# Expert hidden-activation transposes on TensorE moved to float32r operands through shared-address views

A Trainium2 kernel in raw Bass, reviewed for correctness before it was run.

## The reference

~~~python
import jax, jax.numpy as jnp
from jax import lax
import numpy as np
D_MODEL = 1024
BATCH = 1
SEQ = 256
DEPTH = 2
EPS = 1e-6
HEAD_DIM = 64
ROPE_THETA = 10000.0
BLOCK = 128
SWA_HEADS = 8
SWA_KV_HEADS = 2
SWA_WINDOW = BLOCK
DSA_HEADS = 8
DSA_KV_HEADS = 2
IDX_HEADS = 4
IDX_DIM = 64
DSA_TOPK = 256
RET_HEADS = 4
RET_KEY_DIM = 64
RET_VAL_DIM = 128
RET_CHUNK = 128
POOL_WINDOWS = (2, 4, 8, 16)
POOL_GROUP_DIM = 128
N_BRANCH = 4
BRANCH_WIDTH = 512
MEM_LEN = 256
X_HEADS = 4
X_HEAD_DIM = D_MODEL // X_HEADS
D_FF = (7 * D_MODEL) // 2
N_EXPERTS = 8
TOP_K = 2
IN_SIZES = (
    SWA_HEADS * HEAD_DIM, SWA_KV_HEADS * HEAD_DIM, SWA_KV_HEADS * HEAD_DIM,
    DSA_HEADS * HEAD_DIM, DSA_KV_HEADS * HEAD_DIM, DSA_KV_HEADS * HEAD_DIM,
    IDX_HEADS * IDX_DIM, IDX_DIM, IDX_HEADS,
    RET_HEADS * RET_KEY_DIM, RET_HEADS * RET_KEY_DIM, RET_HEADS * RET_VAL_DIM, RET_HEADS * RET_VAL_DIM,
    len(POOL_WINDOWS) * POOL_GROUP_DIM,
    N_BRANCH * D_MODEL,
)
D_IN = sum(IN_SIZES)
kernel_name = "hybrid_gated_parallel_mixer_block"
def rms_norm(x, g):
    xf = x.astype(jnp.float32)
    y = xf * lax.rsqrt(jnp.mean(xf * xf, axis=-1, keepdims=True) + EPS)
    return (y * g.astype(jnp.float32)).astype(x.dtype)
def rope_tables(positions):
    inv = 1.0 / (ROPE_THETA ** (jnp.arange(0, HEAD_DIM, 2, dtype=jnp.float32) / HEAD_DIM))
    ang = positions.astype(jnp.float32)[..., None] * inv
    return jnp.cos(ang)[:, :, None, :], jnp.sin(ang)[:, :, None, :]
def apply_rope(x, cos, sin):
    x1, x2 = jnp.split(x.astype(jnp.float32), 2, axis=-1)
    return jnp.concatenate([x1 * cos - x2 * sin, x2 * cos + x1 * sin], axis=-1).astype(x.dtype)
def sliding_window_attention(q, k, v, sink):
    B, T, Hq, Dh = q.shape
    Hkv = k.shape[2]
    G = Hq // Hkv
    nb = T // BLOCK
    qb = q.reshape(B, nb, BLOCK, Hkv, G, Dh)
    kb = k.reshape(B, nb, BLOCK, Hkv, Dh)
    vb = v.reshape(B, nb, BLOCK, Hkv, Dh)
    prev = lambda z: jnp.concatenate([jnp.zeros_like(z[:, :1]), z[:, :-1]], axis=1)
    kw = jnp.concatenate([prev(kb), kb], axis=2)
    vw = jnp.concatenate([prev(vb), vb], axis=2)
    s = jnp.einsum("bnqhgd,bnkhd->bnhgqk", qb, kw).astype(jnp.float32) * (Dh ** -0.5)
    qi = jnp.arange(BLOCK)[:, None] + BLOCK
    ki = jnp.arange(2 * BLOCK)[None, :]
    rel = qi - ki
    band = (rel >= 0) & (rel < SWA_WINDOW)
    blk = jnp.arange(nb)[:, None, None]
    mask = band[None] & ((blk > 0) | (ki >= BLOCK)[None])
    s = jnp.where(mask[None, :, None, None], s, -jnp.inf)
    sk = sink.astype(jnp.float32).reshape(Hkv, G)[None, None, :, :, None, None]
    m = jnp.maximum(jnp.max(s, axis=-1, keepdims=True), sk)
    p = jnp.exp(s - m)
    p = p / (jnp.sum(p, axis=-1, keepdims=True) + jnp.exp(sk - m))
    o = jnp.einsum("bnhgqk,bnkhd->bnqhgd", p.astype(v.dtype), vw)
    return o.reshape(B, T, Hq * Dh)
def dsa_attention(q, k, v, q_idx, k_idx, w_idx):
    B, T, Hq, Dh = q.shape
    Hkv = k.shape[2]
    G = Hq // Hkv
    nb = T // BLOCK
    n_sel = min(DSA_TOPK, T // 4)
    to_blocks = lambda z: jnp.moveaxis(z.reshape(B, nb, BLOCK, *z.shape[2:]), 1, 0)
    gather = jax.vmap(lambda table, idx: table[idx])
    key_pos = jnp.arange(T)
    def one_block(args):
        q_b, qi_b, wi_b, start = args
        t = start + jnp.arange(BLOCK)
        logits = jnp.einsum("bqhd,bsd->bqhs", qi_b, k_idx).astype(jnp.float32) * (IDX_DIM ** -0.5)
        score = jnp.einsum("bqhs,bqh->bqs", jax.nn.relu(logits), wi_b.astype(jnp.float32))
        causal = key_pos[None, :] <= t[:, None]
        score = jnp.where(causal[None], score, -jnp.inf)
        _, idx = lax.top_k(score, n_sel)
        valid = idx <= t[None, :, None]
        k_sel = gather(k, idx)
        v_sel = gather(v, idx)
        qg = q_b.reshape(B, BLOCK, Hkv, G, Dh)
        s = jnp.einsum("bqhgd,bqkhd->bqhgk", qg, k_sel).astype(jnp.float32) * (Dh ** -0.5)
        s = jnp.where(valid[:, :, None, None, :], s, -jnp.inf)
        p = jax.nn.softmax(s, axis=-1)
        o = jnp.einsum("bqhgk,bqkhd->bqhgd", p.astype(v.dtype), v_sel)
        return o.reshape(B, BLOCK, Hq * Dh)
    starts = jnp.arange(nb, dtype=jnp.int32) * BLOCK
    out = lax.map(one_block, (to_blocks(q), to_blocks(q_idx), to_blocks(w_idx), starts))
    return jnp.moveaxis(out, 0, 1).reshape(B, T, Hq * Dh)
def retention(q, k, v, g):
    B, T, H, Dk = q.shape
    Dv = v.shape[-1]
    C = RET_CHUNK
    nc = T // C
    f32 = jnp.float32
    log_gamma = jnp.log1p(-(2.0 ** (-5.0 - jnp.arange(H, dtype=f32))))
    pos = jnp.arange(C, dtype=f32)
    rel = pos[:, None] - pos[None, :]
    decay = jnp.where(rel >= 0, jnp.exp(log_gamma[:, None, None] * jnp.maximum(rel, 0.0)), 0.0)
    q_decay = jnp.exp(log_gamma[:, None] * (pos + 1.0))[None, :, :, None]
    k_decay = jnp.exp(log_gamma[:, None] * (C - 1.0 - pos))[None, :, :, None]
    chunk_decay = jnp.exp(log_gamma * C)[None, :, None, None]
    to_chunks = lambda z: z.astype(f32).reshape(B, nc, C, H, z.shape[-1]).transpose(1, 0, 3, 2, 4)
    qc, kc, vc = to_chunks(q), to_chunks(k * (Dk ** -0.5)), to_chunks(v)
    def step(state, inp):
        qb, kb, vb = inp
        inner = jnp.einsum("bhnm,bhmv->bhnv", jnp.einsum("bhnd,bhmd->bhnm", qb, kb) * decay, vb)
        cross = jnp.einsum("bhnd,bhdv->bhnv", qb, state) * q_decay
        state = state * chunk_decay + jnp.einsum("bhmd,bhmv->bhdv", kb * k_decay, vb)
        return state, inner + cross
    state0 = jnp.zeros((B, H, Dk, Dv), f32)
    _, out = lax.scan(step, state0, (qc, kc, vc))
    out = out.transpose(1, 0, 3, 2, 4).reshape(B, T, H, Dv)
    out = out * lax.rsqrt(jnp.mean(out * out, axis=-1, keepdims=True) + EPS)
    return (jax.nn.silu(g.astype(f32)) * out.reshape(B, T, H * Dv)).astype(v.dtype)
def multiscale_pool(u, pool_w, pool_scale):
    B, T, _ = u.shape
    G = len(POOL_WINDOWS)
    uf = u.astype(jnp.float32).reshape(B, T, G, POOL_GROUP_DIM)
    csum = jnp.cumsum(uf, axis=1)
    t = jnp.arange(T)
    pooled = []
    for gi, w in enumerate(POOL_WINDOWS):
        c = csum[:, :, gi]
        lag = jnp.pad(c, ((0, 0), (w, 0), (0, 0)))[:, :T]
        cnt = jnp.minimum(t + 1, w).astype(jnp.float32)[None, :, None]
        pooled.append((c - lag) / cnt)
    pooled = jnp.stack(pooled, axis=2)
    y = jnp.einsum("btgc,gcd->btgd", pooled - uf, pool_w.astype(jnp.float32))
    return (y.reshape(B, T, G * POOL_GROUP_DIM) * pool_scale.astype(jnp.float32)).astype(u.dtype)
def token_mixer(h, cos, sin, w_in, sink, w_branch, w_out, pool_w, pool_scale):
    B, T, _ = h.shape
    proj = h @ w_in
    splits = np.cumsum(IN_SIZES)[:-1].tolist()
    (a_q, a_k, a_v, b_q, b_k, b_v, i_q, i_k, i_w,
     r_q, r_k, r_v, r_g, p_u, gates) = jnp.split(proj, splits, axis=-1)
    heads = lambda z, n: z.reshape(B, T, n, -1)
    rope = lambda z: apply_rope(z, cos, sin)
    o_a = sliding_window_attention(rope(heads(a_q, SWA_HEADS)), rope(heads(a_k, SWA_KV_HEADS)),
                                   heads(a_v, SWA_KV_HEADS), sink)
    o_b = dsa_attention(rope(heads(b_q, DSA_HEADS)), rope(heads(b_k, DSA_KV_HEADS)),
                        heads(b_v, DSA_KV_HEADS), rope(heads(i_q, IDX_HEADS)),
                        rope(i_k[:, :, None, :])[:, :, 0], i_w * (IDX_HEADS ** -0.5))
    o_c = retention(rope(heads(r_q, RET_HEADS)), rope(heads(r_k, RET_HEADS)),
                    heads(r_v, RET_HEADS), r_g)
    o_d = multiscale_pool(p_u, pool_w, pool_scale)
    branches = jnp.stack([o_a, o_b, o_c, o_d], axis=2)
    up = jnp.einsum("btnc,ncd->btnd", branches, w_branch)
    gate = jax.nn.sigmoid(gates.reshape(B, T, N_BRANCH, D_MODEL).astype(jnp.float32)).astype(h.dtype)
    merged = jnp.sum(gate * up, axis=2)
    return merged @ w_out
def memory_cross_attention(h, m, w_xq, w_xkv, w_xo):
    B, T, _ = h.shape
    M = m.shape[1]
    q = (h @ w_xq).reshape(B, T, X_HEADS, X_HEAD_DIM)
    k, v = jnp.split(m @ w_xkv, 2, axis=-1)
    k = k.reshape(B, M, X_HEADS, X_HEAD_DIM)
    v = v.reshape(B, M, X_HEADS, X_HEAD_DIM)
    s = jnp.einsum("bthd,bmhd->bhtm", q, k).astype(jnp.float32) * (X_HEAD_DIM ** -0.5)
    p = jax.nn.softmax(s, axis=-1)
    o = jnp.einsum("bhtm,bmhd->bthd", p.astype(v.dtype), v).reshape(B, T, X_HEADS * X_HEAD_DIM)
    return o @ w_xo
def swiglu(h, w_gu, w_down):
    g, u = jnp.split(h @ w_gu, 2, axis=-1)
    return (jax.nn.silu(g) * u) @ w_down
def moe_ffn(h, router_w, w_gu, w_down):
    logits = (h @ router_w).astype(jnp.float32)
    top_val, top_idx = lax.top_k(logits, TOP_K)
    top_w = jax.nn.softmax(top_val, axis=-1)
    gate = jnp.sum(jax.nn.one_hot(top_idx, N_EXPERTS, dtype=jnp.float32) * top_w[..., None], axis=-2)
    gate = gate.astype(h.dtype)
    out = jnp.zeros_like(h)
    for e in range(N_EXPERTS):
        out = out + gate[..., e:e + 1] * swiglu(h, w_gu[e], w_down[e])
    return out
def setup_inputs(seed: int = 0) -> dict:
    key = jax.random.key(seed)
    ks = jax.random.split(key, 24)
    f32 = jnp.float32
    n_dense = (DEPTH + 1) // 2
    n_moe = DEPTH // 2
    n_pool = len(POOL_WINDOWS)
    xw = X_HEADS * X_HEAD_DIM
    def dense(k, shape, fan_in):
        return jax.random.normal(k, shape, f32) * (fan_in ** -0.5)
    def gain(k, shape, scale=0.02):
        return 1.0 + scale * jax.random.normal(k, shape, f32)
    return {
        "x": jax.random.normal(ks[0], (BATCH, SEQ, D_MODEL), f32),
        "mem": jax.random.normal(ks[1], (BATCH, MEM_LEN, D_MODEL), f32),
        "positions": jnp.arange(SEQ, dtype=jnp.int32)[None, :]
        + jax.random.randint(ks[2], (BATCH, 1), 0, 1024, dtype=jnp.int32),
        "norm_mix": gain(ks[3], (DEPTH, D_MODEL)),
        "w_in": dense(ks[4], (DEPTH, D_MODEL, D_IN), D_MODEL),
        "attn_sink": 0.5 * jax.random.normal(ks[5], (DEPTH, SWA_HEADS), f32),
        "w_branch": dense(ks[6], (DEPTH, N_BRANCH, BRANCH_WIDTH, D_MODEL), BRANCH_WIDTH),
        "w_out": dense(ks[7], (DEPTH, D_MODEL, D_MODEL), D_MODEL),
        "pool_w": dense(ks[8], (DEPTH, n_pool, POOL_GROUP_DIM, POOL_GROUP_DIM), POOL_GROUP_DIM),
        "pool_scale": gain(ks[9], (DEPTH, n_pool * POOL_GROUP_DIM), 0.1),
        "norm_cross": gain(ks[10], (DEPTH, D_MODEL)),
        "norm_mem": gain(ks[11], (DEPTH, D_MODEL)),
        "w_xq": dense(ks[12], (DEPTH, D_MODEL, xw), D_MODEL),
        "w_xkv": dense(ks[13], (DEPTH, D_MODEL, 2 * xw), D_MODEL),
        "w_xo": dense(ks[14], (DEPTH, xw, D_MODEL), xw),
        "norm_ffn": gain(ks[15], (DEPTH, D_MODEL)),
        "dense_w_gu": dense(ks[16], (n_dense, D_MODEL, 2 * D_FF), D_MODEL),
        "dense_w_down": dense(ks[17], (n_dense, D_FF, D_MODEL), D_FF),
        "router_w": dense(ks[18], (n_moe, D_MODEL, N_EXPERTS), D_MODEL),
        "moe_w_gu": dense(ks[19], (n_moe, N_EXPERTS, D_MODEL, 2 * D_FF), D_MODEL),
        "moe_w_down": dense(ks[20], (n_moe, N_EXPERTS, D_FF, D_MODEL), D_FF),
        "norm_final": gain(ks[21], (D_MODEL,)),
    }
def reference(x, mem, positions, norm_mix, w_in, attn_sink, w_branch, w_out, pool_w, pool_scale,
              norm_cross, norm_mem, w_xq, w_xkv, w_xo, norm_ffn, dense_w_gu, dense_w_down,
              router_w, moe_w_gu, moe_w_down, norm_final):
    cos, sin = rope_tables(positions)
    for layer in range(DEPTH):
        h = rms_norm(x, norm_mix[layer])
        x = x + token_mixer(h, cos, sin, w_in[layer], attn_sink[layer], w_branch[layer],
                            w_out[layer], pool_w[layer], pool_scale[layer])
        h = rms_norm(x, norm_cross[layer])
        m = rms_norm(mem, norm_mem[layer])
        x = x + memory_cross_attention(h, m, w_xq[layer], w_xkv[layer], w_xo[layer])
        h = rms_norm(x, norm_ffn[layer])
        if layer % 2 == 0:
            x = x + swiglu(h, dense_w_gu[layer // 2], dense_w_down[layer // 2])
        else:
            x = x + moe_ffn(h, router_w[layer // 2], moe_w_gu[layer // 2], moe_w_down[layer // 2])
    return rms_norm(x, norm_final)
_drawn_inputs = setup_inputs
def setup_inputs(seed=0):
    import zlib
    import numpy as np
    out = dict(_drawn_inputs(seed))
    spreads = {}
    factors = {'attn_sink': 4.372, 'norm_cross': 2.667, 'norm_final': 2.747}
    for name, (base, spread) in spreads.items():
        noise = np.random.default_rng([zlib.crc32(name.encode()), seed]).standard_normal(out[name].shape)
        drawn = base * np.exp(spread * noise) if base else spread * noise
        out[name] = __import__('jax').numpy.asarray(drawn.astype(out[name].dtype))
    for name, factor in factors.items():
        out[name] = (out[name] * factor).astype(out[name].dtype)
    return out
~~~

## The kernel before

This version passed the check below.

Parts that the change does not touch are left out, as marked.

~~~python
import math
from contextlib import ExitStack
import numpy as np
import concourse.bass as bass
from concourse import mybir
F32 = mybir.dt.float32
F32R = mybir.dt.float32r
I32 = mybir.dt.int32
U32 = mybir.dt.uint32
ALU = mybir.AluOpType
ACT = mybir.ActivationFunctionType
AX = mybir.AxisListType
P = 128
EPS = 1e-6
ROPE_THETA = 10000.0
HEAD_DIM = 64
N_SEL = 64
NEG = -1.0e30
TAKEN = -3.0e38
TWO_PI = 2.0 * math.pi
PI2_A = 6.28125
PI2_B = 4059 / 2.0 ** 21
PI2_C = TWO_PI - PI2_A - PI2_B
TRIG_DECAY = 4
TRIG_SINES = 8
TRIG_REDUCED = 19
ROUTE_MEMBER = 9
ROUTE_DIFF = 12
NO_SLOT = 1000.0
SLOTS = 6
CYCLE = 6
LEAD = 5
EXPERT_LO = 6
LOW_LEAD = 4
UNIT = 512
XUNITS = 4
XW = [1024, 1024, 1024, 512]
class Chunk:
    def __init__(self, name, ktiles, n, parity):
        self.name, self.ktiles, self.n, self.parity = name, ktiles, n, parity
        self.blocks = ktiles // 4
        self.numbers = [None] * self.blocks
def plan_chunks():
    spec = [("pu", 8, 512), ("idx", 8, 324), ("bq", 8, 512), ("kv", 8, 512), ("aq", 8, 512),
            ("rqk", 8, 512), ("rv", 8, 512), ("rg", 8, 512)]
    for branch in "DCAB":
        for half in range(2):
            spec += [(f"gate{branch}{half}", 8, 512), (f"up{branch}{half}", 4, 512)]
    spec += [(name, 8, 512) for name in ("xkv0", "out0", "out1", "xkv1", "xq0", "xq1", "xkv2", "xkv3", "xo0", "xo1")]
    chunks = [Chunk(name, kt, n, i % 2) for i, (name, kt, n) in enumerate(spec)]
    by_name = {c.name: c for c in chunks}
    order = []
    for c in chunks:
        if c.name in ("pu", "xo0"):
            pair = by_name["idx" if c.name == "pu" else "xo1"]
            order += [(c, 0), (pair, 0), (c, 1), (pair, 1)]
        elif c.name not in ("idx", "xo1"):
            order += [(c, i) for i in range(c.blocks)]
    for n, (c, i) in enumerate(order):
        c.numbers[i] = n
    return chunks, order
def plan_dense(units):
    order = [("g", 0, 0), ("u", 0, 0), ("g", 0, 1), ("u", 0, 1)]
    for u in range(1, units):
        order += [(w, u, i) for w in "gu" for i in range(2)] + [("d", u - 1, i) for i in range(2)]
    return order + [("d", units - 1, i) for i in range(2)]
class Signal:
    def __init__(self, sem, steps):
        self.sem, self.steps = sem, list(steps)
    def at(self, turn, step):
        return turn * len(self.steps) + (self.steps.index(step) + 1)
GROUPS = ["a0", "a1", "b0", "b1"]
def plan_job():
    order = [(w, 0, i) for w in "gu" for i in range(pieces(0))]
    for v in range(1, XUNITS):
        order += [(w, v, i) for w in "gu" for i in range(pieces(v))] + [("d", v - 1, i) for i in range(pieces(v - 1))]
    return order + [("d", XUNITS - 1, i) for i in range(pieces(XUNITS - 1))]
def pieces(v):
    return XW[v] // 256
def small_uses(layer):
    uses = ["h0", "h1", "h2", "h3"]
    if layer == 0:
        uses += ["w0", "w1", "w2", "w3"]
    uses += ["pool0", "pool1", "pooly0", "pooly1", "tr_idx0", "tr_idx1",
             "tr_bq0", "tr_bq1", "lg0a", "lg0b", "tr_kv0", "tr_kv1", "lg1a", "lg1b", "tr_aq0", "tr_aq1",
             "tr_rqk0", "tr_rqk1", "s_a0_0", "s_a0_1", "st0", "st1", "st2", "st3",
             "p_a0_0", "p_a0_1", "ro0", "ro1", "o_a0", "s_a1_0", "s_a1_1", "s_a1_2", "s_a1_3",
             "p_a1_0", "p_a1_1", "p_a1_2", "p_a1_3", "o_a1", "tC0", "tC1", "s_b0_0", "s_b0_1", "tA0", "tA1",
             "p_b0_0", "p_b0_1", "o_b0", "s_b1_0", "s_b1_1", "s_b1_2", "s_b1_3",
             "p_b1_0", "p_b1_1", "p_b1_2", "p_b1_3", "o_b1", "tB0", "tB1",
             "m0", "m1", "m2", "m3", "xk0", "xk1", "c0", "c1", "c2", "c3", "xk2", "xk3", "xq0", "xq1",
             "xs00", "xs10", "xq2", "xq3", "xp00", "xp10", "xs01", "xs11", "xo00", "xo10", "xt0", "xt1",
             "xp01", "xp11", "xo01", "xo11", "xt2", "xt3", "f0", "f1", "f2", "f3"]
    return uses
def build(nc, x_in, mem_in, positions, norm_mix, w_in, attn_sink, w_branch, w_out, pool_w, pool_scale,
          norm_cross, norm_mem, w_xq, w_xkv, w_xo, norm_ffn, dense_w_gu, dense_w_down, router_w,
          moe_w_gu, moe_w_down, norm_final, out):
    DEPTH, D = norm_mix.shape
    T = x_in.shape[1]
    NT = T // P
    KD = D // P
    E, F = moe_w_down.shape[1], moe_w_down.shape[2]
    UNITS = F // UNIT
    JOBS_MAX = E + 3
    assert NT == 2 and KD == 8 and UNITS == 7 and E == 8 and DEPTH == 2
    CHUNKS, ORDER = plan_chunks()
    CH = {c.name: c for c in CHUNKS}
    DENSE = plan_dense(UNITS)
    JOB = plan_job()
    UNIT_BLOCKS = 6
    MIX_BLOCKS = len(ORDER)
    FFN_BLOCKS = UNITS * UNIT_BLOCKS
    LAYER_BLOCKS = MIX_BLOCKS + FFN_BLOCKS
    assert len(DENSE) == FFN_BLOCKS and sum(XW) == F and 2 * max(XW) <= 4 * UNIT
    assert len(JOB) % CYCLE == 0 and len(JOB) % EXPERT_LO == 0
    assert MIX_BLOCKS % CYCLE == 0 and FFN_BLOCKS % CYCLE == 0 and CYCLE == SLOTS
    SMALL = [small_uses(layer) for layer in range(DEPTH)]
    small_bank = [{name: i % 4 for i, name in enumerate(uses)} for uses in SMALL]
    ctx = ExitStack()
    with ctx:
        def sb(name, shape, dt=F32):
            return ctx.enter_context(nc.sbuf_tensor(name, shape, dt))
        def sb_shared(name, shape, low_name, low_shape):
            with nc.sbuf_tensor(name, shape, F32) as plain:
                pass
            return plain, sb(low_name, low_shape, F32R)
        def sem(name):
            return ctx.enter_context(nc.semaphore(name))
        x = sb("x", [P, NT, D])
        tok = sb("tok", [P, NT, D])
        memT, expert_lo0 = sb_shared("memT", [P, KD, T], "expert_lo0", [P, 4 * UNIT])
        stat0 = sb("stat0", [P, 2, 8, T], F32R)
        stat1 = sb("stat1", [P, 2, 8, T], F32R)
        raw, low_in_place = sb_shared("raw", [P, SLOTS, 4, UNIT], "low_in_place", [P, SLOTS, 4, UNIT])
        w_hi = sb("w_hi", [P, SLOTS, 4, UNIT], F32R)
        rvg, expert_lo1 = sb_shared("rvg", [P, 2, NT, 512], "expert_lo1", [P, 4 * UNIT])
        pu_rv = rvg[:, 0, :, :]
        rg = rvg[:, 1, :, :]
        v_ab = sb("v_ab", [P, NT, 2, 128])
        o_buf, expert_lo2 = sb_shared("o_buf", [P, 2, NT, 512], "expert_lo2", [P, 4 * UNIT])
        heads_t, expert_lo3 = sb_shared("heads_t", [P, 17, T], "expert_lo3", [P, 17 * T])
        area, area_low = sb_shared("area", [P, 4096], "area_low", [P, 4096])
        area_a, area_b = area[:, 0:2048], area[:, 2048:4096]
        expert_lo4 = area_low[:, 1024:3072]
        gate = sb("gate", [P, NT, 512])
        roped = gate
        work = sb("work", [P, T])
        sel_mask = sb("sel_mask", [P, P + T])
        ident = sb("ident", [P, P])
        shapes, expert_lo5 = sb_shared("shapes", [P, 2112], "expert_lo5", [P, 2112])
        decay = shapes[:, 0:1024].rearrange("p (h n) -> p h n", h=4)
        pool_m0 = shapes[:, 1024:1600].rearrange("p (g n) -> p g n", g=4)
        mask_a, mask_c = shapes[:, 1600:1856], shapes[:, 1856:2112]
        pool_m1 = sb("pool_m1", [P, 4, P])
        cos2 = sb("cos2", [P, NT, 64])
        sin1 = sb("sin1", [P, NT, 32])
        nsin1 = sb("nsin1", [P, NT, 32])
        gains = sb("gains", [P, 72])
        pw = o_buf[:, 0, 0, :].rearrange("p (g n) -> p g n", g=4)
        sink_sb = sb("sink_sb", [P, DEPTH, 8])
        rw = sb("rw", [P, KD, 8])
        pos_i = sb("pos_i", [P, NT], I32)
        pos_f = sb("pos_f", [P, NT])
        eps_sb = sb("eps_sb", [P, 1])
        ones, triu, slots_iota = pool_m1[:, 0, :], pool_m1[:, 1, :], pool_m1[:, 2, :]
        ss = sb("ss", [P, NT])
        rt = sb("rt", [P, NT])
        rs_mix = sb("rs_mix", [P, NT])
        rs_cross = sb("rs_cross", [P, NT])
        rs_ffn = sb("rs_ffn", [P, NT])
        rs_mem = sb("rs_mem", [P, NT])
        iw = sb("iw", [P, NT, 4])
        smx = sb("smx", [P, 8])
        sm = sb("sm", [P, 8])
        snm = sb("snm", [P, 8])
        sds = sb("sds", [P, 8])
        ses = sb("ses", [P, 8])
        ssum = sb("ssum", [P, 8])
        sinv = sb("sinv", [P, 8])
        top8 = sb("top8", [P, 8])
        rss = sb("rss", [P, NT, 4])
        rrt = sb("rrt", [P, NT, 4])
        rrs = sb("rrs", [P, NT, 4])
        def view(area, lo, *shape):
            n = int(np.prod(shape))
            names = "abcd"[:len(shape)]
            pat = f"p ({' '.join(names)}) -> p {' '.join(names)}"
            return area[:, lo:lo + n].rearrange(pat, **dict(zip(names, shape)))
        scores = view(area_a, 0, 8, T)
        rope1 = view(area_a, 0, NT, 512)
        rope2 = view(area_a, 1024, NT, 512)
        probs_t = view(area_b, 0, 16, P)
        pooled_t = view(area_b, 0, 4, T)
        relu_sb = view(area_b, 1024, 4, T)
        q_tok = view(area_b, 0, NT, D)
        k_tok = view(area_a, 0, NT, D)
        v_tok = o_buf[:, :, :, :].rearrange("p a t n -> p (a t n)").rearrange("p (t n) -> p t n", t=NT)
        decayed = tok[:, :, :].rearrange("p t d -> p (t d)")[:, 0:1536].rearrange("p (h n) -> p h n", h=4)
        x_probs_t = view(area_b, 0, NT, 8, P)
        xs_scores = view(area_a, 0, NT, 4, T)
        mem_junk = view(heads_t[:, :, :].rearrange("p a t -> p (a t)"), 0, NT, D)
        kT_x = heads_t[:, 0:8, :]
        qT_x = heads_t[:, 8:16, :]
        merged = tok
        hid = view(area_a, 0, NT, 512)
        silu_g = view(area_b, 0, NT, 512)
        flat_heads = heads_t[:, :, :].rearrange("p a t -> p (a t)")
        y_sb = view(flat_heads, 2048, D)
        pick = view(flat_heads, 3072, NT, P)
        wpick = view(flat_heads, 3328, NT, P)
        wpick_t = view(flat_heads, 3584, NT, P)
        rt_area = view(flat_heads, 3840, 512)
        final_gain = gate[:, :, :].rearrange("p t n -> p (t n)")
        rt_diff, rt_exp = rt_area[:, 132:134], rt_area[:, 134:136]
        x_hid = area_a[:, 0:1024]
        x_silu = area_b[:, 1024:2048]
        feed_t = view(area_b, 0, KD, T)
        expert_lo_bufs = [expert_lo0, expert_lo1, expert_lo3, expert_lo2, expert_lo4, expert_lo5]
        slot_of = sb("slot_of", [P, NT, JOBS_MAX + 1])
        gate_of = sb("gate_of", [P, NT, JOBS_MAX + 1])
        route_i = sb("route_i", [P, 4], I32)
        gain_rows = area_b[0:72, 1024:1024 + P]
        ang = view(area_b, 0, NT, 32)
        turns_f = view(area_b, 64, NT, 32)
        turns_i = area_b[:, 128:192].bitcast(I32).rearrange("p (a b) -> p a b", a=NT)
        red = view(area_b, 192, NT, 32)
        red2 = view(area_b, 256, NT, 32)
        over = view(area_b, 320, NT, 32)
        inv_freq = view(area_b, 384, 32)
        bank = [ctx.enter_context(nc.psum_tensor(f"bank{i}", [P, 512], F32)) for i in range(8)]
        def acc(c, t):
            return bank[2 * c.parity + t]
        def small(layer, name):
            return bank[4 + small_bank[layer][name]]
        x_landed = sem("x_landed")
        gains_landed = sem("gains_landed")
        mem_landed = sem("mem_landed")
        inputs_landed = sem("inputs_landed")
        pool_w_landed = sem("pool_w_landed")
        final_landed = sem("final_landed")
        stored = sem("stored")
        raw_landed = [sem(f"raw_landed{i}") for i in range(SLOTS)]
        kv_landed = [sem(f"kv_landed{i}") for i in range(2)]
        hi_done = sem("hi_done")
        lo_done = sem("lo_done")
        block_used = sem("block_used")
        small_full = Signal(sem("small_full"), [f"{l} {s}" for l in range(DEPTH) for s in SMALL[l]])
        bank_free = [Signal(sem(f"bank_free{b}"), [f"{l} {s}" for l in range(DEPTH) for s in SMALL[l] if small_bank[l][s] == b])
                     for b in range(4)]
        acc_free = [Signal(sem(f"acc_free{q}"), [c.name for c in CHUNKS if c.parity == q and c.name not in ("bq", "aq", "rqk")]) for q in range(2)]
        consts_ready = sem("consts_ready")
        const_step = sem("const_step")
        trig_step = sem("trig_step")
        trig_dve = sem("trig_dve")
        setup_full = sem("setup_full")
        setup_free = sem("setup_free")
        norm_names = ["mix", "cross", "ffn"]
        norm_act = Signal(sem("norm_act"), [f"{n} {s}" for n in norm_names for s in ("sq", "root")])
        norm_dve = Signal(sem("norm_dve"), [f"{n} {s}" for n in norm_names for s in ("sq", "inv")])
        mem_act = Signal(sem("mem_act"), ["sq", "root"])
        mem_dve = Signal(sem("mem_dve"), ["sq", "inv"])
        tokens_act = sem("tokens_act")
        ends_act = Signal(sem("ends_act"), ["sq", "root"])
        ends_dve = Signal(sem("ends_dve"), ["added", "sq", "inv"])
        final_rows = sem("final_rows")
        act_hi = Signal(sem("act_hi"), [f"h{i}" for i in range(4)] + ["pooly0", "pooly1", "tC0", "tC1", "tA0", "tA1",
                                        "tB0", "tB1", "mem low", "mem high", "m0", "m1", "m2", "m3"]
                        + [f"c{i}" for i in range(4)] + [f"xt{i}" for i in range(4)] + [f"f{i}" for i in range(4)])
        mem_split = Signal(sem("mem_split"), ["low", "high"])
        mem_turned = Signal(sem("mem_turned"), ["w0", "w1", "w2", "w3"])
        ROPE_CHUNKS = ["idx", "bq", "kv", "aq", "rqk"]
        rope_mult = Signal(sem("rope_mult"), [f"{c}{t}" for c in ROPE_CHUNKS for t in range(NT)])
        rope_add = Signal(sem("rope_add"), [f"{c}{t}" for c in ROPE_CHUNKS for t in range(NT)])
        weigh = Signal(sem("weigh"), [f"{t} head{h}" for t in range(NT) for h in range(4)])
        rank = Signal(sem("rank"), [f"{t} {s}" for t in range(NT) for s in
                                    ["causal"] + [f"{w}{i}" for i in range(8) for w in ("top", "take")] + ["left", "mask"]])
        rank_alone = sem("rank_alone")
        wait_alone = sem("wait_alone")
        soft_dve = {g: Signal(sem(f"soft_dve_{g}"), ["max", "sunk", "shift", "sink shift", "total", "inv"]
                              if g[0] == "a" else ["max", "shift", "inv"]) for g in GROUPS}
        soft_act = {g: Signal(sem(f"soft_act_{g}"), ["exp"] + (["sink exp"] if g[0] == "a" else [])) for g in GROUPS}
        ret_act = Signal(sem("ret_act"), ["squares", "root"])
        ret_dve = Signal(sem("ret_dve"), ["inv"])
        up_added = Signal(sem("up_added"), [f"{b}{h}" for b in "CAB" for h in range(2)])
        xsoft_dve = Signal(sem("xsoft_dve"), [f"{s}{i}" for i in range(2) for s in ("max", "shift", "inv")])
        dense_tr = Signal(sem("dense_tr"), ["tr"])
        dense_silu = Signal(sem("dense_silu"), ["silu"])
        dense_hid = Signal(sem("dense_hid"), ["hid"])
        dense_hi = Signal(sem("dense_hi"), ["hi"])
        dense_lo = Signal(sem("dense_lo"), ["lo"])
        dense_acc = Signal(sem("dense_acc"), ["half0", "half1"])
        ffn_tr = Signal(sem("ffn_tr"), ["tr"])
        ffn_silu = Signal(sem("ffn_silu"), ["silu"])
        ffn_hid = Signal(sem("ffn_hid"), ["hid"])
        ffn_hi = Signal(sem("ffn_hi"), ["hi"])
        ffn_lo = Signal(sem("ffn_lo"), ["lo"])
        y_copied = Signal(sem("y_copied"), ["y"])
        pick_ready = Signal(sem("pick_ready"), ["pick"])
        weight_ready = Signal(sem("weight_ready"), ["weighted"])
        gather_full = Signal(sem("gather_full"), ["low", "high"])
        gather_hi = Signal(sem("gather_hi"), ["low", "high"])
        gather_lo = Signal(sem("gather_lo"), ["low", "high"])
        picks_full = Signal(sem("picks_full"), ["picks"])
        picks_copied = Signal(sem("picks_copied"), ["picks"])
# ... lines 305 to 333 left out
        PLANNED = ([(0, c, i) for c, i in ORDER] + [("dense", step, None) for step in DENSE]
                   + [(1, c, i) for c, i in ORDER])
        EXPERTS_BASE = LAYER_6 + MIX_6
# ... lines 337 to 477 left out
        def _(gp):
# ... lines 479 to 482 left out
            def settle():
                gp.wait_ge(const_step, made[0])
            step(gp.memset(ident[:, :], 0.0))
            step(gp.memset(eps_sb[:, :], EPS))
            settle()
            step(gp.affine_select(out=ident[:, :], in_=ident[:, :], compare_op=ALU.not_equal, fill=1.0, base=0,
                                  pattern=[[-1, P]], channel_multiplier=1))
            settle()
# ... lines 491 to 516 left out
            for g in range(4):
                for m in (pool_m0, pool_m1):
                    step(gp.tensor_tensor(m[:, g, 0:P], m[:, g, 0:P], ident[:, :], ALU.subtract))
            step(gp.memset(mask_c[:, :], 0.0))
            settle()
# ... lines 522 to 944 left out
        def _(dve):
# ... lines 946 to 1390 left out
            def expert_work(j, o, first):
                which, v, i = JOB[o]
                turn = j * XUNITS + v
                if which == "u" and last_piece(v, i):
# ... lines 1395 to 1398 left out
                    for h in range(XW[v] // 512):
                        ins = dve.tensor_tensor(x_hid[:, h * 512:(h + 1) * 512], bank[2 + h][:, :],
                                                x_silu[:, h * 512:(h + 1) * 512], ALU.mult)
                    ins.then_inc(ffn_hid.sem, 1)
# ... lines 1403 to 1579 left out
        def _(pe):
# ... lines 1581 to 1605 left out
            def transposes(layer, name, tiles):
                b = opened(layer, name)
                for i, src in enumerate(tiles):
                    ins = pe.transpose(b[:, i * P:(i + 1) * P], src, ident[:, :])
                ins.then_inc(small_full.sem, 1)
            def rows_t(layer, name, src, q):
# ... lines 1612 to 1837 left out
                    released(layer, "xq0")
                    rows_t(layer, "xq0", q_tok, 0)
                    rows_t(layer, "xq1", q_tok, 1)
                elif at == ("xq1", 1):
                    for name in ("xk0", "xk1", "xq0", "xq1"):
                        emptied(layer, name)
                    cross_scores(layer, 0)
                elif at == ("xkv2", 0):
                    released(layer, "xq1")
                    rows_t(layer, "xq2", q_tok, 2)
                    rows_t(layer, "xq3", q_tok, 3)
                elif at == ("xkv2", 1):
                    cross_probs(layer, 0)
                    for name in ("xk2", "xk3", "xq2", "xq3"):
                        emptied(layer, name)
                    cross_scores(layer, 1)
                elif at == ("xo1", 1) and layer:
                    router_products(0)
                    feed_rows(layer, 1)
                    router_products(1)
            def router_products(half):
                if half == 0:
                    pe.wait_ge(inputs_landed, 3 * 16)
                    pe.wait_ge(consts_ready, 5)
                for k in range(4 * half, 4 * half + 4):
                    if k % 2 == 0:
                        emptied(1, f"f{k // 2}")
                    for t in range(NT):
                        ins = pe.matmul(bank[t][:, 0:8], feed_t[:, k, t * P:(t + 1) * P], rw[:, k, :],
                                        start=(k == 0), stop=(k == KD - 1))
                if half:
                    ins.then_inc(route_full, 1)
            def ready(layer, name, i):
                needs = {("pu", 0): "h1", ("pu", 1): "h3", ("upD0", 0): "pooly1", ("upC0", 0): "tC1", ("upA0", 0): "tA1",
                         ("upB0", 0): "tB1", ("out0", 0): "m1", ("out0", 1): "m3", ("xq0", 0): "c1", ("xq0", 1): "c3",
                         ("xo0", 0): "xt1", ("xo0", 1): "xt3"}
                if (name, i) in needs:
                    emptied(layer, needs[name, i])
                elif name == "xkv0":
                    pe.wait_ge(mem_split.sem, mem_split.at(layer, "high" if i else "low"))
            def stationary_of(name):
                if name.startswith("up"):
                    return stat1, (0 if name[2] in "DA" else 4)
                if name.startswith("xkv") or name.startswith("xo"):
                    return stat1, 0
                return stat0, 0
            def mix_block(layer, c, i):
                ready(layer, c.name, i)
                at = CHUNKS.index(c)
                if at >= 2 and i == 0:
                    released(layer, CHUNKS[at - 2].name)
                stationary, k0 = stationary_of(c.name)
                consume(chunk_block(layer, c, i), stationary, k0 + 4 * i, [acc(c, t) for t in range(NT)], c.n,
                        i == 0, i == c.blocks - 1, between=lambda: within(layer, c.name, i))
                after(layer, c.name, i)
            def turn_hidden(u, first):
                pe.wait_ge(dense_hid.sem, dense_hid.at(u, "hid"))
                for t in range(NT):
                    for k in range(4):
                        ins = pe.transpose(bank[first + t][:, k * P:(k + 1) * P], hid[:, t, k * P:(k + 1) * P], ident[:, :])
                ins.then_inc(dense_tr.sem, 1)
            def dense_within(which, u, i):
                if (which, u, i) == ("d", UNITS - 2, 1):
                    turn_hidden(UNITS - 1, 0)
                elif (which, u, i) == ("d", UNITS - 1, 1):
                    mix_rows(0)
            def dense_unit_block(which, u, i):
                b = dense_block(which, u, i)
                if which == "d":
                    if i == 0:
                        pe.wait_ge(dense_lo.sem, dense_lo.at(u, "lo"))
                    if u:
                        pe.wait_ge(dense_acc.sem, dense_acc.at(u - 1, f"half{i}"))
                    consume(b, stat1, 4 * (u % 2), [bank[4 + 2 * i + t] for t in range(NT)], UNIT, True, True,
                            between=lambda: dense_within(which, u, i))
                    return
                if u and i == 0:
                    if which == "g":
                        pe.wait_ge(dense_silu.sem, dense_silu.at(u - 1, "silu"))
                    else:
                        pe.wait_ge(dense_hid.sem, dense_hid.at(u - 1, "hid"))
                if u == 0 and which == "g":
                    emptied(0, "f3" if i else "f1")
                consume(b, stat0, 4 * i, [bank[2 * "gu".index(which) + t] for t in range(NT)], UNIT, i == 0, i == 1)
                if which == "g" and i == 1 and u:
                    if u >= 2:
                        pe.wait_ge(dense_acc.sem, dense_acc.at(u - 2, "half0"))
                    turn_hidden(u - 1, 4)
                if (which, u, i) == ("g", 0, 0):
                    feed_rows(0, 1)
            def expert_products(b, dsts, stationary, k0, cols, ktiles, first, last):
                wh, wl = expert_hi(b), expert_low(b)
                for k in range(ktiles):
                    x_hi, x_lo = stationary[:, 0, k0 + k, cols], stationary[:, 1, k0 + k, cols]
                    for h, dst in enumerate(dsts):
                        at = slice((k * len(dsts) + h) * 512, (k * len(dsts) + h) * 512 + 512)
                        start, stop = first and k == 0, last and k == ktiles - 1
                        pe.matmul(dst[:, :], x_hi, wh[:, at], start=start, stop=False)
                        pe.matmul(dst[:, :], x_hi, wl[:, at], start=False, stop=False)
                        ins = pe.matmul(dst[:, :], x_lo, wh[:, at], start=False, stop=stop)
                ins.then_inc(block_used, 1)
            def expert_block(j, o, first):
                which, v, i = JOB[o]
                turn, b = j * XUNITS + v, (job_base(j), o)
                if which == "g" and i == 0:
                    if v or not first:
                        pe.wait_ge(ffn_silu.sem, ffn_silu.at(turn - 1, "silu"))
                    if v == 0:
                        pe.wait_ge(gather_lo.sem, gather_lo.at(j, "low"))
                elif (which, v, i) == ("g", 0, 2):
                    pe.wait_ge(gather_lo.sem, gather_lo.at(j, "high"))
                elif which == "u" and i == 0 and (v or not first):
                    pe.wait_ge(ffn_hid.sem, ffn_hid.at(turn - 1, "hid"))
                elif which == "d" and i == 0:
                    pe.wait_ge(ffn_lo.sem, ffn_lo.at(turn, "lo"))
                    if v == 0 and not first:
                        pe.wait_ge(y_copied.sem, y_copied.at(j - 1, "y"))
                pe.wait_ge(lo_done, number(b) + (1 + SLOTS))
                if which == "d":
                    expert_products(b, [bank[6], bank[7]], stat1, 2 * i, slice((v % 2) * P, (v % 2) * P + P),
                                    2, v == 0 and i == 0, v == XUNITS - 1 and last_piece(v, i))
                else:
                    two, ktiles = 2 * "gu".index(which), KD // pieces(v)
                    expert_products(b, [bank[two + h] for h in range(XW[v] // 512)], stat0, ktiles * i, slice(0, P),
                                    ktiles, i == 0, last_piece(v, i))
            def expert_after(j, o, first):
                which, v, i = JOB[o]
                turn = j * XUNITS + v
                if not first and (which, v, i) == ("u", 0, 0):
                    scatter(j - 1, 0, 4)
                elif not first and (which, v, i) == ("g", 1, 0):
                    pe.wait_ge(scatter_added.sem, scatter_added.at(j - 1, "t0"))
                    scatter(j - 1, 1, 4)
                elif which == "g" and v and last_piece(v, i):
                    if v == 1 and not first:
                        pe.wait_ge(scatter_added.sem, scatter_added.at(j - 1, "t1"))
                    if v == 2:
                        pe.wait_ge(picks_copied.sem, picks_copied.at(j, "picks"))
                    turn_expert(turn - 1, v - 1)
                elif (which, v, i) == ("d", 0, 1):
                    pe.wait_ge(weight_ready.sem, weight_ready.at(j, "weighted"))
                    for t in range(NT):
                        ins = pe.transpose(bank[4][:, t * P:(t + 1) * P], wpick[:, t, :], ident[:, :])
                    ins.then_inc(picks_full.sem, 1)
                elif (which, v, i) == ("d", XUNITS - 2, 1):
                    turn_expert(turn + 1, v + 1)
                elif (which, v, i) == ("d", XUNITS - 2, 3):
                    pe.wait_ge(ffn_lo.sem, ffn_lo.at(turn + 1, "lo"))
                    pe.wait_ge(pick_ready.sem, pick_ready.at(j + 1, "pick"))
                    gather(0)
                elif (which, v, i) == ("d", XUNITS - 1, 0):
                    gather(1)
            def turn_expert(turn, v):
                pe.wait_ge(ffn_hid.sem, ffn_hid.at(turn, "hid"))
                for k in range(XW[v] // P):
                    ins = pe.transpose(bank[4 + k // 4][:, (k % 4) * P:(k % 4) * P + P], x_hid[:, k * P:(k + 1) * P], ident[:, :])
                ins.then_inc(ffn_tr.sem, 1)
            def gather(i):
                for k in range(4):
                    kt = 4 * i + k
                    for t in range(NT):
                        ins = pe.matmul(bank[4 + i][:, k * P:(k + 1) * P], tok[:, t, kt * P:(kt + 1) * P],
                                        pick[:, t, :], start=(t == 0), stop=(t == NT - 1))
                ins.then_inc(gather_full.sem, 1)
            def scatter(j, t, first):
                if t == 0:
                    pe.wait_ge(y_copied.sem, y_copied.at(j, "y"))
                    pe.wait_ge(picks_copied.sem, picks_copied.at(j, "picks"))
                for half in range(2):
                    ins = pe.matmul(bank[first + half][:, :], wpick_t[:, t, :], y_sb[:, half * 512:(half + 1) * 512],
                                    start=True, stop=True)
                ins.then_inc(scatter_full.sem, 1)
            def expert_job(j, first):
                for o in range(len(JOB)):
                    expert_block(j, o, first)
                    expert_after(j, o, first)
            pe.sem_inc(block_used, SLOTS)
            pe.wait_ge(consts_ready, 1)
            pe.wait_ge(gains_landed, 5 * 16)
            pe.transpose(bank[0][:, 0:72], gain_rows[0:72, :], ident[0:72, 0:72]).then_inc(setup_full, 1)
            pe.wait_ge(x_landed, 16)
            for q in range(4):
                rows_t(0, f"h{q}", x, q)
            pe.wait_ge(setup_free, 1)
            for layer in range(DEPTH):
                for c, i in ORDER:
                    mix_block(layer, c, i)
                if layer == 0:
                    for step in DENSE:
                        dense_unit_block(*step)
            member = rt_area[:, 96:112].rearrange("p (t e) -> p t e", t=NT)
            pe.wait_ge(route_dve, ROUTE_MEMBER)
            pe.matmul(bank[6][:, 0:8], triu, member[:, 0, :], start=True, stop=True)
            pe.matmul(bank[6][:, 8:16], triu, member[:, 1, :], start=True, stop=False)
            pe.matmul(bank[6][:, 8:16], ones, member[:, 0, :], start=False, stop=True)
            pe.matmul(bank[6][:, 16:24], ones, member[:, 0, :], start=True, stop=False)
            pe.matmul(bank[6][:, 16:24], ones, member[:, 1, :], start=False, stop=True).then_inc(route_full, 1)
            pe.wait_ge(tokens_act, 1)
            pe.wait_ge(pick_ready.sem, pick_ready.at(0, "pick"))
            gather(0)
            gather(1)
            expert_job(0, True)
            pe.wait_ge(routed, 1)
            n_jobs = pe.value_load(route_i[0:1, 3:4], min_val=0, max_val=3) + E
            with pe.Fori(1, n_jobs) as j:
                expert_job(j, False)
            pe.wait_ge(gather_lo.sem, gather_lo.at(n_jobs, "high"))
            scatter(n_jobs - 1, 0, 4)
            scatter(n_jobs - 1, 1, 2)
_INS = ["x", "mem", "positions", "norm_mix", "w_in", "attn_sink", "w_branch", "w_out", "pool_w", "pool_scale",
        "norm_cross", "norm_mem", "w_xq", "w_xkv", "w_xo", "norm_ffn", "dense_w_gu", "dense_w_down", "router_w",
        "moe_w_gu", "moe_w_down", "norm_final"]
def kernel(**inputs):
    import numpy as _np
    import concourse.bacc as _bacc
    from concourse import mybir as _mybir
    from concourse.bass_utils import run_bass_kernel_spmd as _run
    nc = _bacc.Bacc("TRN2", target_bir_lowering=False, num_devices=1, dynamic_dma_scratch_size=64)
    arrays, args = {}, []
    for name in _INS:
        a = _np.ascontiguousarray(inputs[name])
        arrays[f"in_{name}"] = a
        args.append(nc.dram_tensor(f"in_{name}", a.shape, _mybir.dt.from_np(a.dtype), kind="ExternalInput").ap())
    args.append(nc.dram_tensor("out_0", inputs["x"].shape, _mybir.dt.float32, kind="ExternalOutput").ap())
    build(nc, *args)
    r = _run(nc, [arrays], core_ids=[0])
    return r.results[0]["out_0"]
~~~

## The change

The expert loop turns each unit's hidden activations with TensorE transposes before the down projection. The change issues those transposes with float32r operands instead of float32, so that they take the cheaper float32r path. The input is read through the existing float32r twin of `area`, the identity gets a float32r twin at the same address, and the PSUM destination is bitcast so that input and output types agree. Data placement, semaphores and all other transposes stay as they were.

~~~diff
--- before.py
+++ after.py
@@ -145,9 +145,9 @@
         gate = sb("gate", [P, NT, 512])
         roped = gate
         work = sb("work", [P, T])
         sel_mask = sb("sel_mask", [P, P + T])
-        ident = sb("ident", [P, P])
+        ident, ident_r = sb_shared("ident", [P, P], "ident_r", [P, P])
         shapes, expert_lo5 = sb_shared("shapes", [P, 2112], "expert_lo5", [P, 2112])
         decay = shapes[:, 0:1024].rearrange("p (h n) -> p h n", h=4)
         pool_m0 = shapes[:, 1024:1600].rearrange("p (g n) -> p g n", g=4)
         mask_a, mask_c = shapes[:, 1600:1856], shapes[:, 1856:2112]
@@ -1989,9 +1989,10 @@
                     gather(1)
             def turn_expert(turn, v):
                 pe.wait_ge(ffn_hid.sem, ffn_hid.at(turn, "hid"))
                 for k in range(XW[v] // P):
-                    ins = pe.transpose(bank[4 + k // 4][:, (k % 4) * P:(k % 4) * P + P], x_hid[:, k * P:(k + 1) * P], ident[:, :])
+                    ins = pe.transpose(bank[4 + k // 4][:, (k % 4) * P:(k % 4) * P + P].bitcast(F32R),
+                                       area_low[:, k * P:(k + 1) * P], ident_r[:, :])
                 ins.then_inc(ffn_tr.sem, 1)
             def gather(i):
                 for k in range(4):
                     kt = 4 * i + k
~~~

## The check

The check is the build for the chip, then a run in the instruction-level simulator with its race detector on. The run must end, and the outputs must be finite and agree with the reference within bounds. The ways it can end:

A. it passes
B. a data race: two accesses to the same memory (SBUF, PSUM or DRAM) that nothing orders, a PSUM bank conflict among them
C. a semaphore race: a wait that different increments can meet, or an increment or clear that is not ordered with a wait and can change what the wait sees
D. deadlock or hang: instructions wait on each other for ever, whether the build finds the cycle, the simulator stops, or the run times out
E. NaN or inf turns up in an output or on the way
F. wrong values: finite, but they differ from the reference by more than the check allows
G. a read of memory that was never written or still holds another tile's data, or an access out of bounds
H. the build refuses the kernel: no space, an operand or instruction that the hardware rules do not allow, or a check of the builder such as low-precision accumulation
I. the chip stops the program with an error

## The review, before the run

**Addresses.** `x_hid = area_a[:, 0:1024]` is `area[:, 0:1024]`. `area_low` is `[P, 4096]` at the same address as `area`. The new input `area_low[:, k * P:(k + 1) * P]` therefore names the same bytes for k = 0..7. `expert_lo4 = area_low[:, 1024:3072]` starts exactly where the read range ends, and `x_silu` is `area[:, 3072:4096]`, so neither overlaps it.

**Allocation of `ident`.** `sb_shared` opens and closes the plain tensor, then takes the float32r one. Both are `[P, P]` with 4-byte elements, so the second gets the freed slot, as for `area` and `shapes`. No extra SBUF is used, and `shapes` still follows. If the two did not coincide, `ident_r` would be unwritten. The existing pairs rely on the same mechanism, and their sizes also match.

**Reads under another name.** This is new. In the code shown, `expert_lo*` and `low_in_place` exist as float32r destinations for the low parts. Here `ident_r` is never written under its own name, and `area_low[:, 0:1024]` has no float32r writer. The writers are `gp.memset`/`gp.affine_select` on `ident` and `dve.tensor_tensor(x_hid…)`, all float32. Byte-addressed SBUF makes this harmless. A builder rule that float32r operands come from float32r writers would have to see through two tensor names to object. The use of separate handles, rather than a bitcast, looks chosen to avoid that.

**Ordering.** `ident` is complete before `pe.wait_ge(consts_ready, 1)`, and PE already transposes with it immediately afterwards. `x_hid` is produced before `ffn_hid`, and `turn_expert` still begins with `pe.wait_ge(ffn_hid.sem, ffn_hid.at(turn, "hid"))`. The release is still one `ins.then_inc(ffn_tr.sem, 1)` on the last transpose. No wait, increment or consumer changed, so faster transposes meet the same happens-before edges.

**Counts.** `XW` gives 8, 8, 8 and 4 transposes per job, 28 in all, with one `ffn_tr` increment per turn and four per job. That is the same as before, for job 0 and for every trip of `Fori(1, n_jobs)`.

**PSUM.** Destinations are bank 4 for k = 0..3 and bank 5 for k = 4..7, in four 128-column slices each. The output stays four bytes wide, so the 2-byte pairing hazard of transposes does not apply. The transposes do not accumulate. The later uses of these banks shown, `gather` and `scatter`, open with start flags, and the picks transpose also does not accumulate. `picks_copied` and `scatter_added` guard the banks as before.

**Operand rules.** Input, identity and output are all float32r, so a same-type requirement for transposes is met. `.bitcast` on a sliced access pattern is already used for `turns_i`. Shapes are 128×128. The output bitcast is to an equal-width type, and later float32 readers see the same bytes.

**Numerics.** This deserves the least trust, together with the builder's view of `ident_r`. The Trainium skill's PSUM page says transposes write the input dtype uncast, so the bits should pass through, and 0 and 1 in the identity are exact. The hi/lo split then still sees the full float32 value.

If the simulator instead rounded on a float32r read or write, the hidden values would lose their low part and `ffn_lo` would be empty. Each hidden value would then carry a small relative error. No top-k or routing choice follows the expert loop, so the error would be diluted by the down-product sum and the residual, not amplified by a flipped selection. Only a tight bound would catch that.

**Uninitialised data.** Every byte of `x_hid[:, 0:XW[v]]` is rewritten by the loop over `XW[v] // 512`. Turn v = 3 writes 512 columns and reads 4 × 128 = 512.

Chances: A 0.72, B 0.02, C 0.01, D 0.01, E 0.02, F 0.08, G 0.03, H 0.10, I 0.01.

Forecast: A.

## The result

The version read memory that it had not written, or went out of bounds.

~~~text
RuntimeError: Attempt to read data for sbuf tensor ident_r (id: 28) accessed memory that's potentially conflicting with
  - ident (line 124, 
~~~

## Why

The fault is reading bytes through a tensor name under which they were never written. `sb_shared` opens the plain tensor and closes it at once (`with nc.sbuf_tensor(name, shape, F32) as plain: pass`), then allocates the low name. The result is two separate tensors intended to share one address. The change makes the identity such a pair: `ident, ident_r = sb_shared("ident", [P, P], "ident_r", [P, P])`.

Every writer of the identity that is visible uses the first name: `gp.memset(ident[:, :], 0.0)` and the `gp.affine_select(out=ident[:, :], ...)` after it. Neither the diff nor the surrounding code writes `ident_r`. The diff adds one reader of it, the last operand of the transpose in `turn_expert`: `ident_r[:, :]`.

In code order that read is first reached in `expert_job(0, True)`. `JOB` starts with the four g and four u pieces of unit 0, then the g pieces of unit 1. After the last of those, `elif which == "g" and v and last_piece(v, i)` calls `turn_expert(0, 0)`. Its k = 0 transpose reads `ident_r`, while the bytes were last written as `ident`. The simulator tracks which tensor the bytes belong to, and it refuses: "Attempt to read data for sbuf tensor ident_r (id: 28) accessed memory that's potentially conflicting with - ident". The message itself treats the two tensors as overlapping, which fits the intended address sharing. The complaint is about ownership.

The other new operand has the same form. `area_low[:, k * P:(k + 1) * P]` reads columns that `dve.tensor_tensor(x_hid[...], ...)` wrote through `area`. The message does not name it. Either the identity was checked first, or something in the omitted lines or in the tool makes `area_low` acceptable. A repair that touches only the identity could therefore fail next on `area_low`.

No repair is shown. The smallest one with a run behind it is to undo both hunks: `ident = sb("ident", [P, P])` and the transpose of `x_hid[:, k * P:(k + 1) * P]` with `ident[:, :]`. The version with those lines passed the check. That cures the fault, because reads and writes then use the same name.

To keep float32r operands, the smallest candidate is to view the written tensors in place: `ident[:, :].bitcast(F32R)` and `x_hid[:, k * P:(k + 1) * P].bitcast(F32R)`, with `ident` again from `sb`. This is not run. A bitcast stays inside one tensor, as `turns_i = area_b[:, 128:192].bitcast(I32)` already does. Nothing shown tells whether the builder accepts a float32r operand whose writer was float32. Writing the identity once more through `ident_r` in the shared slot looks no better: the transposes that read `ident` after that write would then probably meet the same refusal. This too is not run.

The PSUM destination's `.bitcast(F32R)`, the semaphores and the bank use have no part in this failure.

The evidence does not settle whether `area_low` would be refused, whether the float32r transposes would have given right values, or what the cut-off remainder of the message says.

## On a chip

Probably only the checker objects. The Trainium skill's SBUF page describes an operand as a start address with steps and counts, so a tensor name does not reach the engine, and in the code `consts_ready` and `ffn_hid` still order the writes before the reads. Whether a float32r transpose would carry the values through unchanged is not shown by any run.

## The review in hindsight

The review found the exact place and dismissed it. Under "Reads under another name" it says "`ident_r` is never written under its own name, and `area_low[:, 0:1024]` has no float32r writer", and then "Byte-addressed SBUF makes this harmless."

That step argues from the hardware, while the check is a simulator that assigns bytes to tensors. In that paragraph the review considered only a builder rule about float32r writers. H got 0.10, and case G, which covers bytes that still hold another tile's data, got 0.03.

The "Uninitialised data" paragraph then counted which columns of `x_hid` are rewritten, but never asked under which tensor they are read.

The code showed it before any run. `sb_shared` makes two separate allocations, the visible writers of the identity name `ident`, and the new reader names `ident_r`. The review itself called these cross-name reads "new", so the earlier pairs gave no evidence that such a read was allowed. It also took the separate handles as a deliberate choice over a bitcast, which was a reason for trust and not a check.

## What to carry to other kernels

When a change reads data through a second tensor allocated over the first, list the writers and readers by tensor name as well as by address. A simulator that tracks ownership can refuse a read under a name that never wrote the bytes, even when the address, shape and ordering are all right. An alias that serves for reusing space in turn is not thereby a way to reinterpret data. When the tool names one operand, check the instruction's other operands for the same pattern before repairing.
